# A change to a kernel

A Trainium2 kernel in raw Bass. Each change is traced through the code before it is run; then its result is given, and at the end why.

## The inputs

From the reference program:

~~~python
D_MODEL = 1024
BATCH = 1
SEQ = 256
DEPTH = 1
CHUNK = 64
P_DIM = 256
SB_HEAD_DIM = 64
SB_WIDTH = 3 * D_MODEL // 8
SB_HEADS = SB_WIDTH // SB_HEAD_DIM
SB_QBLOCK = 128
ML_HEADS = 4
ML_WIDTH = 3 * D_MODEL // 8
ML_HEAD_DIM = ML_WIDTH // ML_HEADS
CONV_K = 4
SGU_WIDTH = D_MODEL - SB_WIDTH - ML_WIDTH
SGU_GROUPS = 4
SGU_GROUP_DIM = SGU_WIDTH // SGU_GROUPS
SGU_BLOCK = 128
IN_SPLITS = (SB_WIDTH, SB_WIDTH, SB_WIDTH, ML_WIDTH, ML_WIDTH, ML_WIDTH, ML_WIDTH, ML_HEADS, ML_HEADS, SGU_WIDTH, SGU_WIDTH)
N_IN = 3 * SB_WIDTH + 4 * ML_WIDTH + 2 * ML_HEADS + 2 * SGU_WIDTH
N_GROUPS = 4
EXPERTS_PER_GROUP = 8
N_EXPERTS = N_GROUPS * EXPERTS_PER_GROUP
TOP_K = 2
D_EXPERT = D_MODEL // 4
MOE_BLOCK = 512
EPS = 1e-6
F32 = jnp.float32
CONV_WIDTH = D_MODEL
CONV_TAPS = 31
DIFF_HEADS = 8
DIFF_HEAD_DIM = 64
DIFF_V_DIM = 2 * DIFF_HEAD_DIM
QK_WIDTH = DIFF_HEADS * 2 * DIFF_HEAD_DIM
ATTN_WIDTH = DIFF_HEADS * DIFF_V_DIM
ROPE_THETA = 500000.0
Q_BLOCK = 128
TOP_K_2 = 8
def setup_inputs(seed=0):
    out = dict(first_inputs(seed))
    for name, value in second_inputs(seed + 1).items():
        if name != "x":
            out[name + "_2"] = value
    return out
def setup_inputs(seed=0):
    import zlib
    import numpy as np
    out = dict(_drawn_inputs(seed))
    spreads = {}
    factors = {'conv_b': 3.664,
     'igate_b': 46.644,
     'sgu_ln_b': 3.869,
     'router_gb': 3.415,
     'router_eb': 2.961,
     'ple_norm_g': 2.904,
     'norm1_g_2': 2.667,
     'conv_dw_b_2': 4.176,
     'conv_ln_g_2': 3.118,
     'conv_ln_b_2': 7.364,
     'b_pw2_2': 5.397,
     'q_norm_g_2': 4.268,
     'k_norm_g_2': 5.502,
     'lambda_q1_2': 124.96,
     'lambda_k1_2': 124.312,
     'lambda_q2_2': 7.469,
     'lambda_k2_2': 4.346,
     'subln_g_2': 2.757}
    for name, (base, spread) in spreads.items():
        noise = np.random.default_rng([zlib.crc32(name.encode()), seed]).standard_normal(out[name].shape)
        drawn = base * np.exp(spread * noise) if base else spread * noise
        out[name] = __import__('jax').numpy.asarray(drawn.astype(out[name].dtype))
    for name, factor in factors.items():
        out[name] = (out[name] * factor).astype(out[name].dtype)
    return out
~~~

## The kernel

This version passes the check below. Parts that the changes do not touch are left out, as marked.

~~~python
import contextlib
import math
import numpy as np
import concourse.bass as bass
from concourse import mybir
F32 = mybir.dt.float32
I32 = mybir.dt.int32
BF16 = mybir.dt.bfloat16
F32R = mybir.dt.float32r
ALU = mybir.AluOpType
ACT = mybir.ActivationFunctionType
AX = mybir.AxisListType
P = 128
T = 256
TT = T // P
D = 1024
KC = D // P
# ... lines 18 to 121 left out
        both = [sp.value_load(m.lst[0:1, bass.ds(g + (2 + j) * JOBS, 1)], min_val=0, max_val=m.E - 1) for j in range(2)]
# ... lines 123 to 213 left out
def moe_dve(dve, m, ev, ps, shared=None):
# ... lines 215 to 267 left out
        dve.tensor_scalar(m.S, m.iota[:, T:2 * T], m.sc[:, 0:1], None, ALU.is_equal).then_inc(ev(m.p + "S"), 1)
# ... lines 269 to 280 left out
def moe_pe(pe, m, ev, ps, shared=None):
# ... lines 282 to 313 left out
    def one(g, gu, down, gu_here=(), down_here=()):
# ... lines 315 to 347 left out
        for n in range(2):
            for k in range(2):
                for j in range(PER):
                    rows = slice(JOB * j, JOB * j + JOB)
                    last = pe.matmul(ps[rows, BD + n, :], m.hidT[:, k, rows],
                                     m.dring[:, down[j], k * D + n * 512:k * D + n * 512 + 512],
# ... lines 354 to 378 left out
def route_lists_pe(pe, m, ev, ps):
# ... lines 380 to 383 left out
    pe.matmul(b[:, E:2 * E], m.ones, m.mask[:, 0, :], start=True, stop=False)
    pe.matmul(b[:, E:2 * E], m.before_tri, m.mask[:, 1, :], start=False, stop=True)
    pe.matmul(b[:, 2 * E:3 * E], m.ones, m.mask[:, 0, :], start=True, stop=False)
    pe.matmul(b[:, 2 * E:3 * E], m.ones, m.mask[:, 1, :], start=False, stop=True)
    for t in range(TT):
        last = pe.matmul(ps[0:E, BT, 0:1], m.mask[:, t, :], m.ones[:, 0:1], start=(t == 0), stop=(t == TT - 1))
    last.then_inc(ev(m.p + "posp"), 1)
def positions(dve, m, ev, ps):
    E = m.E
    dve.tensor_scalar(m.numbers[0:E, :], m.ones[0:E, :], m.pcol[0:E], None, ALU.mult)
# ... lines 394 to 403 left out
def ranks(dve, m, ev):
    E = m.E
    dve.tensor_scalar(m.more[0:E, :], m.key[0:E, :], m.key_col[0:E, :], None, ALU.is_gt)
    dve.tensor_scalar(m.counts[0:E, :], m.ones[0:E, :], m.st[0:E, 0:1], None, ALU.mult)
# ... lines 408 to 412 left out
def job_lists(dve, m, ev):
# ... lines 414 to 424 left out
    dve.tensor_tensor_scan(m.end, m.ones[:, 0:3 * NQ], m.seg, 0.0, ALU.mult, ALU.add)
# ... lines 426 to 467 left out
def build_program(nc, A, out):
    ctx = contextlib.ExitStack()
    with ctx:
# ... lines 471 to 473 left out
        def ev(name):
            if name not in sems:
                sems[name] = nc.alloc_semaphore(name=name)
            return sems[name]
# ... lines 478 to 483 left out
        x_tm = sb("x_tm", [P, TT, D])
        WORK = 16032
        big = sb("big", [P, TT * D + KC * T + WORK])
        hn_tm = big[:, 0:TT * D].rearrange("p (t d) -> p t d", t=TT)
        hT = big[:, TT * D:TT * D + KC * T].rearrange("p (k t) -> p k t", k=KC)
        work = big[:, TT * D + KC * T:]
        dring = big[:, 0:DOWN_SLOTS * 2 * D].rearrange("p (s x) -> p s x", s=DOWN_SLOTS)
        DOWNS = DOWN_SLOTS * 2 * D - TT * D - KC * T
# ... lines 492 to 507 left out
        parts = sb("parts", [P, TT, D], F32R)
        slot_tok = sb("slot_tok", [P, T], F32R)
        mod = nc.dram_tensor("mod", [1, 6 * D], F32, kind="Internal").ap()
# ... lines 511 to 513 left out
        ones = sb("ones", [P, 192])
        zero = sb("zero", [P, P])
        tri = sb("tri", [P, P])
        ps = ctx.enter_context(nc.psum_tensor("ps", [P, 8, 512], F32))
# ... lines 518 to 545 left out
        scratch = mb("scratch", [P, TT, D])
# ... lines 547 to 555 left out
        def moe_buffers(prefix, E, group_rounds, beyond):
# ... lines 557 to 568 left out
            m.ident, m.ones, m.before_tri = ident[:], ones[:, 0:P], tri[:]
# ... lines 570 to 589 left out
            m.tok3 = take("tok3", [P, 3 * TT, D // 2]).bitcast(BF16)
# ... lines 591 to 594 left out
            m.hidT = m.front[:, 512:768].rearrange("p (a b) -> p a b", a=2)
            m.counts, m.numbers = m.hidT[:, 0, :], m.hidT[:, 1, :]
            m.key, m.more, m.perm = (m.sg[:, E * r:E * r + E] for r in range(3))
            m.picked = m.hid[:, 0:3 * E].rearrange("p (j i) -> p j i", j=PER)
            m.sc, m.scn = take("sc", [P, 2]), take("scn", [P, 2])
            m.S = slot_tok[:]
            m.ys = take("ys", [P, D])
            m.high, m.low = parts[:, 0, :], parts[:, 1, :]
            m.rest = [m.ys, m.xsT.rearrange("p a b -> p (a b)")]
            m.side, m.take = take, carver()
            return m
        m1 = moe_buffers("a_", 32, [1, 2, 1, 1, 1, 1, 1, 1], 16)
        rw = m1.side("rw", [P, KC, 36])
        rb = m1.side("rb", [P, 36])
        g2row = sb("g2row", [P, D])
        bc1 = g2row[:]
        gl = m1.side("gl", [P, TT, 8])
        gv = m1.side("gv", [P, TT, 8])
        gr = m1.side("gr", [P, TT, 8])
        gm = m1.side("gm", [P, TT, 4])
        el = m1.side("el", [P, TT, 32])
        er = m1.side("er", [P, TT, 32])
        v8 = m1.side("v8", [P, TT, 8])
        p_tm = first_only[:, 0:TT * 256].rearrange("p (t d) -> p t d", t=TT)
        pT = m1.take("pT", [P, 2, T])
        pg = m1.take("pg", [P, TT, D])
        def load_gu1(eng, slot, e, sem):
            for j, w in enumerate((A["w_gate"], A["w_up"])):
                eng.dma_start(m1.gu_data(slot)[:, 2048 * j:2048 * j + 2048],
                              w[0][bass.ds(e, 1)].rearrange("o (p k) n -> p (o k n)", p=P)).then_inc(sem, 16)
        m1.load_gu, m1.gu_inc, m1.w_down = load_gu1, 32, A["w_down"][0]
        m1.gu = lambda slot, k: m1.gu_data(slot).rearrange("p (j k n) -> p j k n", j=2, k=KC)[:, :, k, :]
        mc = carver()
        UPAD = TAPS - 1
        uT = mc("uT", [P, KC, UPAD + T])
        convT = mc("convT", [P, KC, T])
        qT = mc("qT", [P, AH, T])
        kT = mc("kT", [P, AH, T])
        v_tm = mc("v_tm", [P, TT, D])
        gc = mc("gc", [P, TT, D])
        pbuf = mc("pbuf", [P, 2, 2, 3 * P])
        dwc = mc("dwc", [P, KC, TAPS])
        cc = mc("cc", [P, 3 * KC])
        cmask = mc("cmask", [P, 3 * P])
        qg = mc("qg", [P, 2, AD])
        subg = mc("subg", [P, 2 * AD])
        lqk = mc("lqk", [P, 4, AD])
        st2 = mc("st2", [P, 128])
        rot = mc("rot", [P, 2, TT, 8])
# ... lines 644 to 649 stand in the diff
        drows = kT.rearrange("p a b -> p (a b)")[0:124, 0:2 * P].rearrange("p (a b) -> p a b", a=2)
        crows = kT.rearrange("p a b -> p (a b)")[0:9 * KC, 2 * P:3 * P]
        mcols = gate_w[:].rearrange("p k n -> p (k n)")
        S_G, S_SC, S_SH, S2_G, S2_SC, S2_SH = (KC * r for r in range(6))
        bcu = kT.rearrange("p a b -> p (a b)").rearrange("p (a b) -> p a b", a=2)
        bc2 = qT.rearrange("p a b -> p (a b)").rearrange("p (a b) -> p a b", a=2)
        x_hat = gc
        posi = sb("posi", [P, TT], I32)
        roti = sb("roti", [P, TT * 8], I32)
        invf = sb("invf", [P, 8])
        m2 = moe_buffers("b_", 64, [1, 2, 3] + [2] * 10 + [1] * 3, 48)
        rw2 = m2.front[:, 0:512].rearrange("p (k n) -> p k n", k=KC)
        rb2 = m2.front[:, 512:576]
        shs, shT = (first_only[:, 512 * j:512 * j + 512].rearrange("p (a b) -> p a b", a=2) for j in range(2))
        scr, cho = (first_only[:, 1024 + 128 * j:1152 + 128 * j].rearrange("p (t e) -> p t e", t=TT) for j in range(2))
        chm = m2.lists[:, 0:128].rearrange("p (t e) -> p t e", t=TT)
        g8 = m2.lists[:, 128:256].rearrange("p (t g e) -> p t g e", t=TT, g=8)
        g1v = m2.lists[:, 256:336].rearrange("p (t r g) -> p t r g", t=TT, r=5)
        out_tm = hn_tm
        SH = (2, 3, 7, 0)
        def load_gu2(eng, slot, e, sem):
            eng.dma_start(m2.gu_data(slot), A["w_exp_gu_2"][0][bass.ds(e, 1)].rearrange(
                "o (p k) n -> p (o k n)", p=P)).then_inc(sem, 16)
        m2.load_gu, m2.gu_inc, m2.w_down = load_gu2, 16, A["w_exp_down_2"][0]
        m2.gu = lambda slot, k: m2.gu_data(slot)[:, k * 512:(k + 1) * 512]
        def colblock(w, c0, n):
            return w[:, c0:c0 + n].rearrange("(k p) n -> p k n", p=P)
        w_in = A["w_in"][0]
        slot_total = [0] * (RING + 1)
        slot_user = [None] * (RING + 1)
        n_loads = 0
        loads = []
        def slot_view(slot, k, n):
            return ring[:, slot, 0:k * n].rearrange("p (k n) -> p k n", k=k)
        def add_load(src, k, n, by, value):
            nonlocal n_loads
            slot = n_loads % RING
            slot_total[slot] += 16
            loads.append(dict(dst=slot_view(slot, k, n), src=src, slot=slot, free=slot_user[slot], here=slot_total[slot]))
            slot_user[slot] = (by, value)
            n_loads += 1
            return len(loads) - 1
        down_total = [0] * DOWN_SLOTS
        def add_moe(m):
            m.before = slot_user[:]
            m.gu_total, m.down_total = slot_total[:], down_total[:]
            base = n_loads % RING
            m.gu_slot = lambda at: (base + at % GU_SLOTS) % RING if at % GU_SLOTS < RING else RING
# ... lines 698 to 713 left out
        L_PROJ = add_load(A["ple_proj_w"][0].rearrange("(k p) n -> p k n", p=P), 2, D, "ple_p", 4)
# ... lines 715 to 723 left out
        L_SD = add_load(A["w_sh_down_2"][0].rearrange("(k p) n -> p k n", p=P), 2, D, "sh_d", 1)
# ... lines 725 to 727 left out
        def load(sp, i):
# ... lines 729 to 731 left out
            sp.dma_start(x["dst"], x["src"]).then_inc(ev(f"w_in{x['slot']}"), 16)
        def norm(act, ready, name, preload=True):
            if preload:
                act.preload_act_table_set(LOG_EXP)
            for t in range(TT):
# ... lines 737 to 740 left out
                act.activation(stat[:, 2 + t:3 + t], stat[:, t:t + 1], ACT.Ln, scale=1.0 / D, bias=EPSC)
# ... lines 742 to 766 left out
        def transposes(pe, src, bank0, name, ready=None):
            for t in range(TT):
                if ready:
                    pe.wait_ge(ev(ready), t + 1)
                for c in range(KC):
                    last = pe.transpose(ps[:, bank0 + c // 2, (c % 2) * T + t * P:(c % 2) * T + (t + 1) * P],
                                        src[:, t, c * P:(c + 1) * P], ident[:])
                    if t == TT - 1 and c % 2:
                        last.then_inc(ev(name), 1)
        with nc.Block() as first:
            @first.sync
            def _(sp):
# ... lines 779 to 781 left out
                def rowdma(dst, src):
                    sp.dma_start(dst, src).then_inc(ev("rows_in"), 16)
# ... lines 784 to 804 left out
                sp.dma_start(bc1, A["norm2_g"].to_broadcast([P, D])).then_inc(ev("n2_in"), 16)
# ... lines 806 to 815 left out
                sp.dma_start(bc1, A["final_g"].rearrange("(a d) -> a d", a=1).to_broadcast([P, D])).then_inc(ev("fg_in"), 16)
# ... lines 817 to 821 left out
                def small(dst, src):
                    sp.dma_start(dst, src).then_inc(ev("w_in_c2"), 16)
                def vec(v, n=D):
# ... lines 825 to 829 left out
                for j, v in enumerate((A["conv_dw_b_2"], A["conv_ln_g_2"], A["conv_ln_b_2"], A["norm1_g_2"],
                                       mod[:, D:2 * D], mod[:, 0:D], A["norm2_g_2"], mod[:, 4 * D:5 * D],
                                       mod[:, 3 * D:4 * D])):
# ... lines 833 to 846 left out
            def _(pool):
# ... lines 848 to 868 left out
                pool.memset(ones[:], 1.0)
# ... lines 870 to 882 left out
                pool.affine_select(out=tri[:], in_=ones[:, 0:P], compare_op=ALU.is_ge, fill=0.0, base=-1,
# ... lines 884 to 909 left out
            def _(act):
# ... lines 911 to 916 left out
                act.activation(stat[:, 2:4], stat[:, 0:2], ACT.Ln, scale=1.0 / D, bias=EPSC)
# ... lines 918 to 930 left out
                def take(dst, view, func=ACT.Copy, **kw):
                    nonlocal g
                    act.wait_ge(ev("proj"), g + 1)
                    act.activation(dst, view(ps[:, g % 4, :]), func, **kw).then_inc(ev("proj_evac"), 1)
# ... lines 935 to 1022 left out
                for t in range(TT):
                    act.activation(parts[:, t, 0:SGW], hn_tm[:, t, SBW + MLW:D], ACT.Square, accum_out=stat[:, 50 + t:51 + t])
# ... lines 1025 to 1054 left out
            def _(dve):
# ... lines 1056 to 1165 left out
                yc = hn_tm[:, :, SBW + MLW:D]
# ... lines 1167 to 1287 left out
            def _(pe):
# ... lines 1289 to 1307 left out
                for i, (kind, m) in enumerate([("T", P), ("T", P), ("tok", 0), ("T", MLD), ("T", MLD), ("tok", 0), ("tok", 0),
                                               ("tok", 0)]):
                    w = loads[L_IN[i]]["dst"]
# ... lines 1311 to 1320 left out
                def ada_part(n):
                    w, bank = loads[L_ADA[n]]["dst"], ps[:, (2, 6)[n % 2], :]
# ... lines 1323 to 1426 left out
                for t in range(TT):
                    for n in range(2):
                        w = loads[L_OUT[n]]["dst"]
# ... lines 1430 to 1446 left out
                def ple_project(t):
                    w = loads[L_PROJ]["dst"]
# ... lines 1449 to 1465 left out
                for t in range(TT):
                    for n in range(2):
                        arrived(pe, L_PLE[n])
                        w = loads[L_PLE[n]]["dst"]
# ... lines 1470 to 1472 left out
                        last.then_inc(ev("ple_g"), 1)
        renew()
        nc.all_engine_barrier()
        def gate_bank(g):
            return (2, 3, 0, 2, 0, 1, 0, 1)[g]
        with nc.Block() as second:
            @second.sync
            def _(sp):
                def small(dst, src, name):
                    sp.dma_start(dst, src).then_inc(ev(name), 16)
                def vec(v, n=D):
                    return v.to_broadcast([P, n])
                for i in (L_A + L_QKV)[RING:]:
                    load(sp, i)
                for i in L_G + L_PW + L_O2 + [L_SGU]:
                    load(sp, i)
                sp.wait_ge(ev("at_s"), AH)
                sp.dma_start(bcu[:, 0, :], vec(A["b_pw2_2"])).then_inc(ev("bcu_in"), 16)
                sp.dma_start(bcu[:, 1, :], vec(mod[:, 2 * D:3 * D])).then_inc(ev("bcu_in"), 16)
                small(g2row[:], vec(A["norm2_g_2"]), "n4_in")
                small(bc2[:, 0, :], vec(mod[:, 4 * D:5 * D]), "n4_in")
                small(bc2[:, 1, :], vec(mod[:, 3 * D:4 * D]), "n4_in")
                load(sp, L_SD)
                moe_sp_first(sp, m2, ev, 0, 2)
                sp.wait_ge(ev("y2_ready"), 2)
                small(rw2, A["w_router_2"][0].rearrange("(k p) n -> p k n", p=P), "rw2_in")
                small(rb2, vec(A["router_bias_2"], 64), "rw2_in")
                load_first_down(sp, m2, ev, 2)
                load_first_down(sp, m2, ev, 3)
                sp.wait_ge(ev("h6_ready"), 1)
                sp.dma_start(g2row[:], vec(mod[:, 5 * D:6 * D])).then_inc(ev("g2_in"), 16)
                moe_sp_first(sp, m2, ev, RING, GU_SLOTS)
                moe_sp_first(sp, m2, ev, 2, m2.before_downs)
                moe_sp(sp, m2, ev)
                for t in range(TT):
                    for n in range(2):
                        sp.wait_ge(ev("out_ready"), 2 * t + n + 1)
                        sp.dma_start(out[0].rearrange("(t p) d -> p t d", p=P)[:, t, n * 512:(n + 1) * 512],
                                     out_tm[:, t, n * 512:(n + 1) * 512]).then_inc(ev("stored"), 16)
                sp.wait_ge(ev("stored"), 64)
            @second.gpsimd
            def _(pool):
                pool.memset(uT[:, :, 0:UPAD], 0.0)
                pool.memset(cmask, 0.0)
                for j in range(ROT):
                    pool.memset(invf[:, j:j + 1], float(np.float32(THETA) ** np.float32(-j / ROT)))
                pool.drain()
                blk = cmask.rearrange("p (a c) -> p a c", a=3)[:, 0:3:2, :]
# ... lines 1521 to 1526 stand in the diff
            def _(act):
                def gate_out(g):
                    act.wait_ge(ev("gates2"), g + 1)
                    dst = (ga, gc)[g // 4]
                    act.copy(dst[:, g % 2, (g % 4) // 2 * 512:(g % 4) // 2 * 512 + 512], ps[:, gate_bank(g), :]).then_inc(
                        ev("gates2_out"), 1)
                norm(act, None, "rstd5", preload=False)
                act.wait_ge(ev("mod_cols"), 1)
                modulated_out(act, "h5_T", "h5T_ready", S_SC, S_SH)
                for c in range(KC):
                    act.wait_ge(ev("u_proj"), 2 * c + 2)
                    act.activation(gc_c[:, c, :], ps[:, 2 * (c % 2) + 1, 0:T], ACT.Sigmoid)
                    act.copy(uT[:, c, UPAD:], ps[:, 2 * (c % 2), 0:T])
                    act.drain().then_inc(ev("u_out"), 1)
                for g in range(12):
                    act.wait_ge(ev("qkv"), g + 1)
                    dst = (q_tm, k_tm, v_tm)[g // 4]
                    act.copy(dst[:, g % 2, (g % 4) // 2 * 512:(g % 4) // 2 * 512 + 512], ps[:, 4 + g % 4, :]).then_inc(
                        ev("qkv_out"), 1)
                    if g == 3:
                        act.drain()
                        act.activation(qk_sq, q_tm, ACT.Square).then_inc(ev("qk_sq"), 1)
                act.drain()
                act.wait_ge(ev("ang"), 1)
                act.activation(rot.rearrange("p a t j -> p (a t j)"), rot.rearrange("p a t j -> p (a t j)"),
                               ACT.Sin).then_inc(ev("rot_ready"), 1)
                act.preload_act_table_set(LOG_EXP)
                act.wait_ge(ev("lam_dot"), 1)
                act.activation(st2[:, 64:66], st2[:, 64:66], ACT.Exp).then_inc(ev("lam_exp"), 1)
                for j in range(2):
                    s32 = st2[:, 32 * j:32 * j + 32]
                    act.wait_ge(ev("qk_ss"), j + 1)
                    if j == 0:
                        act.activation(qk_sq, k_tm[:], ACT.Square).then_inc(ev("qk_sq"), 1)
                    act.activation(s32, s32, ACT.Ln, scale=1.0 / AD, bias=EPSC)
                    act.drain()
                    act.activation(s32, s32, ACT.Exp, scale=-0.5).then_inc(ev("qk_rstd"), 1)
                    if j == 0:
                        act.wait_ge(ev("conv2"), 1)
                        gate_out(0)
                        gate_out(1)
                for j, dst in enumerate((qT, kT)):
                    for c in range(KC):
                        act.wait_ge(ev("qk_T"), 4 * j + c // 2 + 1)
                        act.copy(dst[:, c, :], ps[:, 4 + c // 2, (c % 2) * T:(c % 2 + 1) * T])
                    act.drain().then_inc(ev("qkT_ready"), 1)
                    if j == 0:
                        gate_out(2)
                def weights(h):
                    act.wait_ge(ev("at_max"), h + 1)
                    for mp in range(2):
                        for t, (a, b) in enumerate(((0, P), (P, 3 * P))):
                            v = pbuf[:, h % 2, mp, a:b]
                            j = 4 * (h % 2) + 2 * mp + t
                            act.activation(v, v, ACT.Exp, scale=AD ** -0.5, bias=st2[:, 72 + j:73 + j],
                                           accum_out=st2[:, 80 + j:81 + j])
                    act.drain().then_inc(ev("at_p"), 1)
                weights(0)
                act.wait_ge(ev("cen"), 1)
                act.activation(gc_c, convT, ACT.Square).then_inc(ev("c_sq"), 1)
                for h in range(AH):
                    if h + 1 < AH:
# ... lines 1589 to 1594 stand in the diff
                        act.activation(lnm, lnm, ACT.Exp, scale=-0.5).then_inc(ev("c_rstd"), 1)
                    if h % 2:
# ... lines 1597 to 1603 stand in the diff
                                           bias=cc[:, 2 * KC + c:2 * KC + c + 1])
                        act.drain().then_inc(ev("s_ready"), 1)
                        act.preload_act_table_set(LOG_EXP)
                act.wait_ge(ev("o_ss"), 1)
                act.activation(st2[:, 0:16], st2[:, 0:16], ACT.Ln, scale=1.0 / (2 * AD), bias=EPSC)
                act.drain()
                act.activation(st2[:, 0:16], st2[:, 0:16], ACT.Exp, scale=-0.5).then_inc(ev("o_rstd"), 1)
                for gt in (ga, gc):
                    act.activation(gt, gt, ACT.Sigmoid).then_inc(ev("gates_sig"), 1)
                chunks_out(act, "y2_T", "y2T_ready")
                norm(act, "h5_ready", "rstd6")
                modulated_out(act, "h6_T", "h6T_ready", S2_SC, S2_SH)
                for t in range(TT):
                    act.wait_ge(ev("router2"), t + 1)
                    act.activation(scr[:, t, :], ps[:, t, 0:64], ACT.Sigmoid).then_inc(ev("scores"), 1)
                last_part(act, m2, ev)
                for k in range(2):
                    act.wait_ge(ev("sh_gu"), k + 1)
                    act.activation(shs[:, k, :], ps[:, SH[k], 0:T], ACT.Silu).then_inc(ev("sh_silu"), 1)
                moe_act(act, m2, ev, ps)
            @second.vector
            def _(dve):
                dve.wait_ge(ev("dw_T"), 1)
                dve.tensor_copy(cc, ps[:, 0, 256:256 + 3 * KC])
                dve.tensor_copy(mcols[:, 0:6 * KC], ps[:, 0, 256 + 3 * KC:256 + 9 * KC])
                dve.tensor_copy(dwc.rearrange("p c k -> p k c"), ps[:, 0, 0:248].rearrange("p (k c) -> p k c", c=KC))
                dve.drain()
                for g, sc in ((S_G, S_SC), (S2_G, S2_SC)):
                    dve.scalar_tensor_tensor(mcols[:, sc:sc + KC], mcols[:, sc:sc + KC], 1.0, mcols[:, g:g + KC], ALU.add, ALU.mult)
                dve.drain().then_inc(ev("mod_cols"), 1)
                scale_rows(dve, "rstd5", "hn5_ready")
                dve.wait_ge(ev("w_in_c2"), 16 * 20)
                dve.wait_ge(ev("c2_consts"), 1)
                posf = st2[:, 66:68]
                dve.tensor_copy(posf, posi[:])
                dve.drain()
                for t in range(TT):
                    dve.tensor_scalar(rot[:, 1, t, :], invf[:], posf[:, t:t + 1], None, ALU.mult)
                dve.drain()
                turns = st2[:, 96:112].rearrange("p (t j) -> p t j", t=TT)
                turni = roti[:].rearrange("p (t j) -> p t j", t=TT)
                C1 = 6.28125
                C2 = float(np.float32(TWO_PI - C1))
                for j, quarter in ((0, 0.25), (1, 0.0)):
                    dve.tensor_scalar(turns, rot[:, 1], 1.0 / TWO_PI, quarter, ALU.mult, ALU.add)
                    dve.drain()
                    dve.tensor_copy(turni, turns)
                    dve.drain()
                    dve.tensor_copy(turns, turni)
# ... lines 1653 to 1669 left out
                def conv(*chunks):
                    dve.wait_ge(ev("u_out"), chunks[-1] + 1)
                    for c in chunks:
                        dve.tensor_tensor(uT[:, c, UPAD:], uT[:, c, UPAD:], gc_c[:, c, :], ALU.mult)
                    for k in range(TAPS):
                        dve.drain()
                        for c in chunks:
                            if k == 0:
                                dve.tensor_scalar(convT[:, c, :], uT[:, c, 0:T], dwc[:, c, 0:1], cc[:, c:c + 1],
                                                  ALU.mult, ALU.add)
                            else:
                                dve.scalar_tensor_tensor(convT[:, c, :], uT[:, c, k:k + T], dwc[:, c, k:k + 1],
                                                         convT[:, c, :], ALU.mult, ALU.add)
                def qk_norm(j, x):
                    dve.wait_ge(ev("qkv_out"), 4 * j + 4)
                    xs = x[:].rearrange("p t (g d) -> p (t g) d", d=AD)
                    s32 = st2[:, 32 * j:32 * j + 32]
                    dve.wait_ge(ev("qk_sq"), j + 1)
                    dve.tensor_reduce(s32, qk_sq.rearrange("p t (g d) -> p (t g) d", d=AD), AX.X, ALU.add).then_inc(
                        ev("qk_ss"), 1)
                    dve.wait_ge(ev("qk_rstd"), j + 1)
                    dve.tensor_tensor(xs, xs, s32.unsqueeze(2).to_broadcast([P, 32, AD]), ALU.mult)
                    dve.drain()
                    dve.tensor_tensor(xs, xs, qg[:, j:j + 1, :].to_broadcast([P, 32, AD]), ALU.mult)
                    dve.wait_ge(ev("rot_ready"), 1)
                    dve.drain()
                    g4 = gc.rearrange("p t (r g j) -> p t r g j", g=16, j=ROT)
                    for t in range(TT):
                        xt = x[:, t, :].rearrange("p (g d) -> p g d", d=AD)
                        x1, x2 = xt[:, :, 0:ROT], xt[:, :, ROT:2 * ROT]
                        cos, sin = (rot[:, r, t:t + 1, :].to_broadcast([P, 16, ROT]) for r in range(2))
                        for r, (a, b) in enumerate(((x1, cos), (x2, sin), (x2, cos), (x1, sin))):
                            dve.tensor_tensor(g4[:, t, r], a, b, ALU.mult)
                        dve.drain()
                        dve.tensor_tensor(x1, g4[:, t, 0], g4[:, t, 1], ALU.subtract)
                        dve.tensor_tensor(x2, g4[:, t, 2], g4[:, t, 3], ALU.add)
                    dve.drain().then_inc(ev("k2_ready" if j else "q2_ready"), 1)
                conv(0, 1)
                conv(2, 3)
                conv(4, 5)
                conv(6, 7)
                dve.drain().then_inc(ev("conv2"), 1)
                qk_norm(0, q_tm)
                qk_norm(1, k_tm)
                dve.wait_ge(ev("lam_exp"), 1)
                nlam = st2[:, 68:69]
                dve.tensor_tensor(nlam, lp[:, 1:2], lp[:, 0:1], ALU.subtract)
                dve.drain()
                dve.tensor_scalar(nlam, nlam, -LAMBDA0, None, ALU.add)
                dve.drain()
                def maxima(h):
                    dve.wait_ge(ev("at_s"), h + 1)
                    for mp in range(2):
                        for t, (a, b) in enumerate(((0, P), (P, 3 * P))):
                            j = 4 * (h % 2) + 2 * mp + t
                            dve.tensor_tensor_reduce(out=pbuf[:, h % 2, mp, a:b], in0=ps[:, 4 + 2 * (h % 2) + mp, a:b],
                                                     in1=cmask[:, a:b], scale=1.0, scalar=-3e38, op0=ALU.add, op1=ALU.max,
                                                     accum_out=st2[:, 72 + j:73 + j])
                    j = 72 + 4 * (h % 2)
                    dve.drain()
                    dve.tensor_scalar(st2[:, j:j + 4], st2[:, j:j + 4], -AD ** -0.5, None, ALU.mult).then_inc(ev("at_max"), 1)
                maxima(0)
                dve.wait_ge(ev("c_sum"), 1)
                dve.tensor_scalar(lnm, ps[:, 0, 0:T], 1.0 / D, None, ALU.mult)
                dve.drain()
                dve.tensor_tensor(convT, convT, lnm.unsqueeze(1).to_broadcast([P, KC, T]), ALU.subtract)
                dve.drain().then_inc(ev("cen"), 1)
                def head_out(h):
                    dve.wait_ge(ev("at_o"), h + 1)
                    ot = o_tm[:, :, h * P:(h + 1) * P]
                    dve.tensor_copy(ot, ps[:, 3, 0:2 * P].rearrange(
                        "p (t d) -> p t d", t=TT)).then_inc(ev("at_oe"), 1)
                    dve.drain()
                    osq = lnm.rearrange("p (t d) -> p t d", t=TT)
                    dve.tensor_tensor(osq, ot, ot, ALU.mult)
                    dve.drain()
                    dve.tensor_reduce(st2[:, 0:16].rearrange("p (t h) -> p t h", t=TT)[:, :, h], osq, AX.X, ALU.add)
                for h in range(AH):
                    if h + 1 < AH:
                        if h >= 1:
                            dve.wait_ge(ev("at_T"), h)
                        maxima(h + 1)
                    dve.wait_ge(ev("at_p"), h + 1)
                    j = 80 + 4 * (h % 2)
                    dve.reciprocal(st2[:, j:j + 4], st2[:, j:j + 4])
                    dve.drain()
                    dve.tensor_scalar(st2[:, j + 2:j + 4], st2[:, j + 2:j + 4], nlam, None, ALU.mult)
                    dve.drain()
                    for t, (a, b) in enumerate(((0, P), (P, 3 * P))):
                        p1 = pbuf[:, h % 2, 1, a:b]
                        dve.tensor_scalar(p1, p1, st2[:, j + 2 + t:j + 3 + t], None, ALU.mult)
                    dve.drain()
                    for t, (a, b) in enumerate(((0, P), (P, 3 * P))):
# ... lines 1763 to 1773 stand in the diff
                of = o_tm[:].rearrange("p t (h d) -> p (t h) d", d=2 * AD)
                gf = ga[:].rearrange("p t (h d) -> p (t h) d", d=2 * AD)
                dve.wait_ge(ev("o_rstd"), 1)
                dve.tensor_tensor(of, of, st2[:, 0:16].unsqueeze(2).to_broadcast([P, 16, 2 * AD]), ALU.mult)
                dve.drain()
                dve.tensor_tensor(of, of, subg.unsqueeze(1).to_broadcast([P, 16, 2 * AD]), ALU.mult)
                dve.wait_ge(ev("gates_sig"), 1)
                dve.drain()
                dve.tensor_tensor(of, of, gf, ALU.mult)
                dve.wait_ge(ev("gates_sig"), 2)
                dve.wait_ge(ev("bcu_in"), 32)
                for n in range(2):
                    for t in range(TT):
                        half = slice(n * 512, (n + 1) * 512)
                        tmp = v_tm[:, t, half]
                        dve.wait_ge(ev("pw"), 2 * n + t + 1)
                        dve.tensor_tensor(tmp, ps[:, 2 * n + t, :], bcu[:, 0, half], ALU.add)
                        dve.drain()
                        dve.tensor_tensor(tmp, tmp, gc[:, t, half], ALU.mult)
                        dve.drain()
                        dve.tensor_tensor(gc[:, t, half], tmp, o_tm[:, t, half], ALU.add)
                    dve.drain().then_inc(ev("y2_ready"), 1)
                dve.wait_ge(ev("n4_in"), 48)
                dve.scalar_tensor_tensor(bc2[:, 0, :], bc2[:, 0, :], 1.0, g2row[:], ALU.add, ALU.mult)
                for t in range(TT):
                    for n in range(2):
                        half = slice(n * 512, (n + 1) * 512)
                        dve.wait_ge(ev("o2"), 2 * t + n + 1)
                        dve.tensor_tensor(v_tm[:, t, half], ps[:, 2 * n + t, :], bcu[:, 1, half], ALU.mult)
                        dve.drain()
                        dve.tensor_tensor(x_tm[:, t, half], x_tm[:, t, half], v_tm[:, t, half], ALU.add)
                    dve.drain().then_inc(ev("h5_ready"), 1)
                scale_rows(dve, "rstd6", "hn6_ready", None, x_hat)
                dve.drain()
                for t in range(TT):
                    dve.tensor_tensor(hn_tm[:, t, :], x_hat[:, t, :], bc2[:, 0, :], ALU.mult)
                dve.drain()
                for t in range(TT):
                    dve.tensor_tensor(hn_tm[:, t, :], hn_tm[:, t, :], bc2[:, 1, :], ALU.add)
                dve.drain().then_inc(ev("h6_ready"), 1)
                dve.wait_ge(ev("h6_T"), 4)
                token_parts(dve, m2, ev)
                dve.wait_ge(ev("rw2_in"), 32)
                dve.memset(g1v[:, :, 4, :], FAR)
                dve.wait_ge(ev("scores"), 2)
                dve.tensor_tensor(cho, scr, rb2.unsqueeze(1).to_broadcast([P, TT, 64]), ALU.add)
                dve.drain()
                for t in range(TT):
# ... lines 1822 to 1877 left out
            def _(pe):
                def product(bank, lhs, rhs, name=None, kk=KC, start=True):
                    for k in range(kk):
                        last = pe.matmul(bank, lhs(k), rhs(k), start=(k == 0 and start), stop=(k == kk - 1))
                    if name:
                        last.then_inc(ev(name), 1)
# ... lines 1884 to 1889 left out
                transposes(pe, hn_tm, 4, "h5_T", "hn5_ready")
                pe.wait_ge(ev("h5T_ready"), 1)
                for c in range(KC):
                    a, b = loads[L_A[2 * (c // 4)]], loads[L_A[2 * (c // 4) + 1]]
                    if c % 4 == 0:
                        arrived(pe, L_A[2 * (c // 4)])
                        arrived(pe, L_A[2 * (c // 4) + 1])
                    if c >= 2:
                        pe.wait_ge(ev("u_out"), c - 1)
                    for j, w in enumerate((a["dst"], b["dst"])):
                        product(ps[:, 2 * (c % 2) + j, 0:T], lambda k: w[:, k, (c % 4) * P:(c % 4 + 1) * P],
                                lambda k: hT[:, k, :], "u_proj")
                for g in range(12):
                    if g % 2 == 0:
                        arrived(pe, L_QKV[g // 2])
                    if g >= 4:
                        pe.wait_ge(ev("qkv_out"), g - 3)
                    w = loads[L_QKV[g // 2]]["dst"]
                    product(ps[:, 4 + g % 4, :], tok_tile(g % 2), lambda k: w[:, k, :], "qkv")
                def gate(g, first=True, last=True):
                    if first and g % 2 == 0:
                        arrived(pe, L_G[g // 2])
                    w = loads[L_G[g // 2]]["dst"]
                    for k in range(0 if first else KC // 2, KC if last else KC // 2):
                        mm = pe.matmul(ps[:, gate_bank(g), :], hT[:, k, (g % 2) * P:(g % 2 + 1) * P], w[:, k, :],
                                       start=(k == 0), stop=(k == KC - 1))
                    if last:
                        mm.then_inc(ev("gates2"), 1)
                pe.wait_ge(ev("u_out"), KC)
                gate(0)
                gate(1)
                pe.wait_ge(ev("qkv_out"), 12)
                pe.wait_ge(ev("q2_ready"), 1)
                transposes(pe, q_tm, 4, "qk_T")
                gate(2)
                pe.wait_ge(ev("k2_ready"), 1)
                pe.wait_ge(ev("qkT_ready"), 1)
                transposes(pe, k_tm, 4, "qk_T")
                pe.wait_ge(ev("qkT_ready"), 2)
                def scores(h):
                    if h >= 2:
                        pe.wait_ge(ev("at_max"), h - 1)
                    for mp in range(2):
                        b, bank = AD * mp, ps[:, 4 + 2 * (h % 2) + mp, :]
                        q, k = qT[b:b + AD, h, :], kT[b:b + AD, h, :]
                        pe.matmul(bank[:, 0:P], q[:, 0:P], k[:, 0:P], start=True, stop=True)
                        last = pe.matmul(bank[:, P:3 * P], q[:, P:T], k, start=True, stop=True)
                    last.then_inc(ev("at_s"), 1)
# ... lines 1938 to 1951 stand in the diff
                        pe.wait_ge(ev("gates2_out"), 5)
                    if h == 6:
                        pe.wait_ge(ev("gates2_out"), 6)
                    gate(4 + h // 2, first=(h % 2 == 0), last=(h % 2 == 1))
                    pe.wait_ge(ev("at_a"), h + 1)
                    if h == 0:
                        pe.wait_ge(ev("gates2_out"), 4)
                    for j in range(3):
                        last = pe.transpose(ps[:, 2, j * P:(j + 1) * P], pbuf[:, h % 2, 0, j * P:(j + 1) * P], ident[:])
                    last.then_inc(ev("at_T"), 1)
                    pe.wait_ge(ev("at_Te"), h + 1)
                    vs = [v_tm[:, t, h * P:(h + 1) * P] for t in range(TT)]
                    if h:
                        pe.wait_ge(ev("at_oe"), h)
                    pe.matmul(ps[:, 3, 0:P], aT[:, 0:P], vs[0], start=True, stop=True)
                    pe.matmul(ps[:, 3, P:2 * P], aT[:, P:2 * P], vs[0], start=True, stop=False)
                    pe.matmul(ps[:, 3, P:2 * P], aT[:, 2 * P:3 * P], vs[1], start=False, stop=True).then_inc(ev("at_o"), 1)
                pe.wait_ge(ev("at_oe"), AH)
                pe.wait_ge(ev("gates2_out"), 8)
                pe.wait_ge(ev("s_ready"), 1)
                for n in range(2):
                    arrived(pe, L_PW[n])
                    w = loads[L_PW[n]]["dst"]
                    for t in range(TT):
                        product(ps[:, 2 * n + t, :], lambda k: convT[:, k, t * P:(t + 1) * P], lambda k: w[:, k, :], "pw")
                for n in range(2):
                    pe.wait_ge(ev("y2_ready"), n + 1)
                    for c in range(4 * n, 4 * n + 4):
                        for t in range(TT):
                            last = pe.transpose(ps[:, 4 + c // 2, (c % 2) * T + t * P:(c % 2) * T + (t + 1) * P],
                                                gc[:, t, c * P:(c + 1) * P], ident[:])
                        if c % 2:
                            last.then_inc(ev("y2_T"), 1)
                pe.wait_ge(ev("y2T_ready"), 1)
                for t in range(TT):
                    for n in range(2):
                        arrived(pe, L_O2[n])
                        w = loads[L_O2[n]]["dst"]
                        product(ps[:, 2 * n + t, :], tok_tile(t), lambda k: w[:, k, :], "o2")
                transposes(pe, x_hat, 4, "h6_T", "hn6_ready")
                pe.wait_ge(ev("h6T_ready"), 1)
                pe.wait_ge(ev("rw2_in"), 32)
                for t in range(TT):
                    product(ps[:, t, 0:64], tok_tile(t), lambda k: rw2[:, k, :], "router2")
                def shared_up(j):
                    product(ps[:, SH[j], 0:T], lambda k: loads[L_SGU]["dst"][:, k, j * P:(j + 1) * P], lambda k: hT[:, k, :],
                            "sh_gu")
                def shared_down():
                    pe.wait_ge(ev("sh_hid"), 1)
                    arrived(pe, L_SD)
                    w = loads[L_SD]["dst"]
                    for t in range(TT):
                        for n in range(2):
                            product(ps[:, 2 * t + n, :], lambda k: shT[:, k, t * P:(t + 1) * P],
# ... lines 2006 to 2023 left out
def kernel(**inputs):
# ... lines 2025 to 2034 left out
    out = nc.dram_tensor("out_x", (1, T, D), F32, kind="ExternalOutput").ap()
# ... lines 2036 to 2038 left out
~~~

## The check

Each version is built for the chip and then run in the instruction-level simulator with its race detector on. The run must end, and the outputs must be finite and agree with the reference within bounds. A version can fail by a data race, a semaphore race, a deadlock, NaN or inf, wrong values, a read of memory that it has not written, or a refusal by the build. The simulator fills memory that was never written with NaN and refuses most reads of bytes that still belong to an earlier tile.

## Change 1, to the kernel above

~~~diff
--- before.py
+++ after.py
@@ -644,6 +644,8 @@
         lnm = mc("lnm", [P, T])
         qk_sq = qT.rearrange("p a b -> p (a b)").rearrange("p (t d) -> p t d", t=TT)
         gc_c = gc.rearrange("p t d -> p (t d)").rearrange("p (c t) -> p c t", c=KC)
+        lnsum = gc[:, :, 512:1024]
+        lnsq = gc.rearrange("p t d -> p (t d)")[:, 0:1024].rearrange("p (a b) -> p a b", a=2)
         aT = mc("aT", [P, 3 * P])
         q_tm, k_tm, o_tm = kT.rearrange("p a b -> p (a b)").rearrange("p (t d) -> p t d", t=TT), hn_tm, hn_tm
         ga = uT.rearrange("p a b -> p (a b)")[:, 0:TT * D].rearrange("p (t d) -> p t d", t=TT)
@@ -1521,6 +1523,17 @@
                 pool.affine_select(out=blk, in_=blk, compare_op=ALU.is_ge, fill=-1e30, base=0,
                                    pattern=[[0, 2], [-1, P]], channel_multiplier=1)
                 pool.drain().then_inc(ev("c2_consts"), 1)
+                def add_chunks(src, dst, name):
+                    pool.tensor_tensor(dst, src[:, 0:2, :], src[:, 2:4, :], ALU.add)
+                    pool.drain()
+                    pool.tensor_tensor(dst[:, 0, :], dst[:, 0, :], dst[:, 1, :], ALU.add)
+                    pool.drain()
+                    pool.tensor_tensor(dst[:, 0, 0:T], dst[:, 0, 0:T], dst[:, 0, T:2 * T], ALU.add)
+                    pool.drain().then_inc(ev(name), 1)
+                pool.wait_ge(ev("conv2"), 1)
+                add_chunks(convT.rearrange("p (a b) t -> p a (b t)", b=2), lnsum, "c_added")
+                pool.wait_ge(ev("c_sq"), 1)
+                add_chunks(gc_c.rearrange("p (a b) t -> p a (b t)", b=2), lnsq, "c_sq_added")
                 pool.wait_ge(ev("h6_ready"), 1)
                 moe_pool(pool, m2, ev)
             @second.scalar
@@ -1589,6 +1602,7 @@
                         weights(h + 1)
                     if h == 0:
                         gate_out(3)
+                    if h == 1:
                         act.wait_ge(ev("c_ss"), 1)
                         act.activation(lnm, ps[:, 1, 0:T], ACT.Ln, scale=1.0 / D, bias=EPSC)
                         act.drain()
@@ -1597,7 +1611,7 @@
                         gate_out(4 + h // 2)
                     act.wait_ge(ev("at_T"), h + 1)
                     act.copy(aT, ps[:, 2, 0:3 * P]).then_inc(ev("at_Te"), 1)
-                    if h == 0:
+                    if h == 1:
                         act.wait_ge(ev("c_norm"), 1)
                         for c in range(KC):
                             act.activation(convT[:, c, :], convT[:, c, :], ACT.Silu, scale=cc[:, KC + c:KC + c + 1],
@@ -1763,11 +1777,11 @@
                         p0, p1 = pbuf[:, h % 2, 0, a:b], pbuf[:, h % 2, 1, a:b]
                         last = dve.scalar_tensor_tensor(p0, p0, st2[:, j + t:j + t + 1], p1, ALU.mult, ALU.add)
                     last.then_inc(ev("at_a"), 1)
-                    if h == 0:
+                    if h == 1:
                         dve.wait_ge(ev("c_rstd"), 1)
                         dve.tensor_tensor(convT, convT, lnm.unsqueeze(1).to_broadcast([P, KC, T]), ALU.mult)
                         dve.drain().then_inc(ev("c_norm"), 1)
-                    else:
+                    if h >= 1:
                         head_out(h - 1)
                 head_out(AH - 1)
                 dve.drain().then_inc(ev("o_ss"), 1)
@@ -1938,14 +1952,16 @@
                 scores(0)
                 pe.wait_ge(ev("conv2"), 1)
                 pe.wait_ge(ev("gates2_out"), 3)
-                product(ps[:, 0, 0:T], lambda k: ones[:, 0:P], lambda k: convT[:, k, :], "c_sum")
+                pe.wait_ge(ev("c_added"), 1)
+                product(ps[:, 0, 0:T], lambda k: ones[:, 0:P], lambda k: lnsum[:, 0, 0:T], "c_sum", 1)
                 scores(1)
                 gate(3)
-                pe.wait_ge(ev("c_sq"), 1)
-                product(ps[:, 1, 0:T], lambda k: ones[:, 0:P], lambda k: gc_c[:, k, :], "c_ss")
                 for h in range(AH):
                     if 0 < h < AH - 1:
                         scores(h + 1)
+                    if h == 1:
+                        pe.wait_ge(ev("c_sq_added"), 1)
+                        product(ps[:, 1, 0:T], lambda k: ones[:, 0:P], lambda k: lnsq[:, 0, 0:T], "c_ss", 1)
                     if h == 2:
                         pe.wait_ge(ev("c_rstd"), 1)
                     if h == 4:
~~~

### Trace

1. The hunks, in order.
 - Hunk 1: adds views `lnsum = gc[:, :, 512:1024]` and `lnsq`, flat 0:1024 of `gc` as [P, 2, 512].
 - Hunk 2: the Pool queue gains `add_chunks`, run on `convT` into `lnsum` (after `conv2`, increments `c_added`) and on `gc_c` into `lnsq` (after `c_sq`, increments `c_sq_added`).
 - Hunk 3: the ScalarE wait on `c_ss` and the `lnm` Ln/Exp move from h == 0 to h == 1.
 - Hunk 4: the wait on `c_norm` and the Silu move from h == 0 to h == 1.
 - Hunk 5: the VectorE `convT * lnm` moves to h == 1; `head_out(h - 1)` still runs for h >= 1.
 - Hunk 6: on TensorE, `c_sum` becomes one matmul of `lnsum[:, 0, 0:T]` into bank 0, after `c_added`; the wait on `c_sq` before the loop goes; `c_ss` becomes one matmul of `lnsq[:, 0, 0:T]` into bank 1, at h == 1 after `c_sq_added`.

2. Shapes and arithmetic of `add_chunks`. `convT` is [P, 8, 256], viewed as [P, 4, 512]. The first add gives blocks 0+2 and 1+3 in a [P, 2, 512] destination, the second adds the two, the third adds columns 0:256 and 256:512. The result in `dst[:, 0, 0:256]` is the sum of all 8 chunks. One matmul with `ones` then sums the 128 partitions, so `kk=1` gives the same quantity as eight accumulated matmuls. All operands lie in SBUF, so Pool may use them; the Trainium skill (the GPSIMD page) bars only PSUM there. A `pool.drain()` stands between dependent adds. Each add works on the same partitions in and out, so no core reads another core's partitions.

3. Does `lnsum` collide with VectorE's scratch? While Pool runs, `qk_norm` writes `g4 = gc.rearrange("p t (r g j) -> p t r g j", g=16, j=ROT)` at r = 0..3. `rot` has 8 columns, so each r is 128 elements and r 0..3 covers columns 0:512 of each t. `lnsum` takes columns 512:1024. They are disjoint. The sigmoids in `gc_c` were last read by `conv`, which ends in `dve.drain().then_inc(ev("conv2"), 1)`, and Pool waits for `conv2`.

4. Can `convT` or `lnsum` be overwritten too early? The centring on VectorE waits for `c_sum`, which TensorE raises after `pe.wait_ge(ev("c_added"), 1)`; so Pool's reads of `convT` are over. The Square over all of `gc_c` waits for `cen`, which follows `c_sum` as well as both `qk_norm` calls on VectorE. The reads of `lnsum` are over too.

5. Second pass: `lnsq` is written in place over `src[:, 0:2, :]`, at the same addresses element for element, so no element is overwritten before its own read. The next writer of flat 0:512 is `gate_out(4)`, at h == 1 on ScalarE, after `act.wait_ge(ev("c_ss"), 1)` in the same trip. The TensorE read of `lnsq` raises `c_ss`, and it waited for `c_sq_added`. That access is ordered.

6. `lnm` on VectorE: at h == 0 nothing uses it after the centring. At h == 1 the multiply and its drain come first, then `head_out(0)` reuses `lnm` as `osq`. ScalarE's write of `lnm` follows `c_ss`, hence `c_sq` and `cen`, so the mean has been read. This order holds.

7. Deadlock at h = 1. TensorE: `scores(2)` needs `at_max` 1, then `c_sq_added`, `c_ss`, the second half of gate 4, then `at_a` 2. ScalarE: `weights(2)` needs `at_max` 3, which VectorE raises after `at_T` 1 and `at_s` 3; then `c_ss`, then `gate_out(4)` on `gates2` 5, then `at_T` 2. VectorE gives `at_a` 2 before its wait on `c_rstd`, and `c_norm` needs only `c_rstd`. At h = 2 TensorE waits for `c_rstd`, which ScalarE has reached without needing h = 2. No cycle appears. Later trips keep their old waits. Each new event has one producing queue and one increment.

8. Bank 1: `c_ss` writes it at h = 1; ScalarE reads it before `c_rstd`; gate 5 (bank 1) starts at h = 2 after `pe.wait_ge(ev("c_rstd"), 1)`. Its earlier contents were `u_proj`, released by `pe.wait_ge(ev("u_out"), KC)`. This closes.

9. Bank 0 and the removed wait. The `c_sum` matmul writes `ps[:, 0, 0:T]`. VectorE reads it in `dve.tensor_scalar(lnm, ps[:, 0, 0:T], 1.0 / D, None, ALU.mult)`, after `maxima(0)` and the wait on `c_sum`. `gate_bank` is `(2, 3, 0, 2, 0, 1, 0, 1)`, so gate 4 is bank 0. The loop's `gate(4 + h // 2, first=(h % 2 == 0), last=(h % 2 == 1))` at h = 0 writes bank 0 with `start=True` over 512 columns, covering columns 0:256. What makes that write wait for VectorE's read?
 Before the change it was `pe.wait_ge(ev("c_sq"), 1)`: `c_sq` follows `cen`, and `cen` follows the read of bank 0. That wait is gone.

10. Every TensorE wait now between `c_sum` and gate 4:
 - `scores(1)`: its wait has `if h >= 2`, so there is none; it writes banks 6 and 7.
 - `gate(3)`: odd, so no `arrived`; bank 2.
 - Loop h = 0: `0 < h` is false, and h == 1, 2, 4, 6 are all false.
 - `gate(4, first=True)`: only `arrived(pe, L_G[2])`, for its weights.
 The body of `arrived` is left out, but it names a load. SP issues these loads in the list before its wait on `at_s`. The slot's previous user as printed is a (semaphore, value) of an earlier use of the ring. `c_sum` and the centring are not uses of the ring, so a load's arrival gives no order after VectorE's read.
 `pe.wait_ge(ev("at_a"), 1)`, which does follow the read, stands after the gate call. The new wait on `c_sq_added`, which would also cover it, is met only at h == 1. `gates2_out` 3, taken before `c_sum`, covers only gate 2's earlier contents of bank 0.

11. The two accesses are therefore a VectorE read and a TensorE write of the same bytes in bank 0 with no chain of semaphores between them. The time spent on `scores(1)` and the eight matmuls of gate 3 may let VectorE finish first, but elapsed time is not an order. The Trainium skill's PSUM page says that a TensorE write and a VectorE read of one bank and quadrant must be guarded by semaphore, and that the hardware does not arbitrate. If gate 4 came first, the mean would be gate data; the missing edge exists on every schedule.

12. Weighing. The Pool arithmetic, the aliases inside `gc`, `lnm`, bank 1 and the wait graph hold. The one fault is bank 0 at h = 0: deleting the early wait on `c_sq` also removed the order between VectorE's mean read and gate 4's first matmul. The forecast is that the race detector reports this pair. The residual chance of a pass lies in the detector judging only accesses that meet in time.

Verdict before the run: it fails with a data race (chance of passing: 7 in 100).

### Result

The version failed with a data race.

~~~text
PsumBankConflict: PSUM bank conflict (core 0): DVE READ(ps) and the earlier PE WRITE(ps) both use PSUM bank 0, partitions 0-31, and nothing orders them: the earlier instruction is PE instruction #1902 and engine DVE is only synchronized with PE instructions through #1889.
Prior Instruction I-8732 :  PE Matmult wait:S[w_in1]>=272 out=[dt.float32@ps_set:[[4096, 128], [1, 512]]] in=[dt.float32@ring_set+4096:[[24576, 128], [1, 512]], dt.float32@big_set+2048:[[20128, 128], [1, 128]]] start_tensor_calc=True stop_tensor_calc=False tile_size=(128, 128) tile_position=(0, 0) 
Current Instruction I-7458 : DVE TensorScalarPtr wait:S[c_sum]>=1 out=[dt.float32@big_set+19488:[[20128, 128], [1, 256]]] in=[dt.float32@ps_set:[[4096, 128], [1, 256]], 0.0009765625] op0=AluOpType.mult reverse0=False op1=AluOpType.bypass reverse1=False apply_transpose=False is_tensor_scalar_addr=False is_scalar_tensor_tensor=False is_tensor_tensor_scan=False negate_second_output=False 
~~~

## Trying a fix

Steps 9 to 11 found it. PE #1889 is the `c_sum` matmul; four matmuls of `scores(1)` and eight of `gate(3)` make `gate(4)`'s first #1902, which waits only on `w_in1`. I-7458 reads bank 0 for `lnm`. A wait on `cen` supplies the order directly.

~~~diff
--- before.py
+++ after.py
@@ -1957,4 +1957,5 @@
                 scores(1)
                 gate(3)
+                pe.wait_ge(ev("cen"), 1)
                 for h in range(AH):
                     if 0 < h < AH - 1:
~~~

`cen` comes from a VectorE drain after the mean read, so `gate(4)` can no longer reach bank 0 early. VectorE needs only `at_s` 1, `at_max`'s inputs and `c_sum` 1 for it, all issued by TensorE before the new wait, so no cycle arises. The event keeps its single increment. `c_ss` stays one matmul at h == 1. The residual risk is a second fault in the moved trip or the Pool sums, hidden by the first report. Chance of passing: 90 in 100.

The patched version passed the check.

The run confirms that a wait on `cen` orders `gate(4)` after the mean read; the patched version was not run on a chip. It cures the fault and keeps the Pool sums. It gives up the overlap of gate 4 with the `convT` subtraction. "VectorE needs only `at_s` 1" is false: its queue first passes waits such as `dve.wait_ge(ev("lam_exp"), 1)`, raised by ScalarE. That one closes no cycle, since ScalarE raises `lam_exp` before `qkT_ready`, for which TensorE has already waited. No other printed place needs mending.

## Why change 1 failed

The Trainium skill's PSUM page decides the case: two engines on one bank and quadrant need a semaphore between them, since the hardware does not arbitrate. Before the change the wait on `c_sq` gave it, because ScalarE raises `c_sq` only after `cen`, and `cen` follows the mean read.

A chip could be harmed too: overlap raises `PSUM_COLLISION`, and a late read takes gate data as the mean. Not run.

The trace in hindsight. Steps 9 and 10 decided it, and they hold: they named the lost `c_sq` wait and found no other TensorE wait that orders gate 4's write after the mean read.

Step 10 rested on the left-out body of `arrived` and on partly unseen ring bookkeeping. The failing run's message settles that gate 4 waited only for its load, and the detector that this load gave no order after the read. The message lists the PE write as the earlier instruction, so the residual doubt about meeting in time is gone too. The patched version leaves the Pool adds as they were, which agrees with steps 2 to 6 in the simulator.

To carry over. When a wait is deleted or moved later with the work it fed, list every later access on that queue that it guarded, up to its new place if it has one, and the accesses on other engines that it guarded through what that queue raises in that stretch. Check which accesses on other engines, in PSUM or in SBUF, the old wait had ordered before them, directly or through a chain, and that another chain still orders each pair that conflicts.
